# A change to a kernel

A Trainium2 kernel in Tile for eight cores. Each change is traced through the code before it is run; then its result is given, and at the end why.

## The reference

~~~python
import math
import jax, jax.numpy as jnp
from jax import lax
import numpy as np
D_MODEL = 1024
BATCH = 1
SEQ = 1024
DEPTH = 1
PLE_DIM = 256
D_POOL = D_MODEL // 2
POOL_WINDOWS = (2, 4, 8, 16)
N_POOL_GROUPS = len(POOL_WINDOWS)
POOL_GROUP_DIM = D_POOL // N_POOL_GROUPS
SB_HEADS = 8
SB_HEAD_DIM = 64
D_SB = SB_HEADS * SB_HEAD_DIM
Q_BLOCK = 128
D_FF = ((8 * D_MODEL // 3 + 255) // 256) * 256
D_IN = D_POOL + 3 * D_SB + 2 * D_MODEL
RMS_EPS = 1e-6
kernel_name = "hybrid_pool_stickbreaking_gated_block"
def rms_norm(x, gain):
    xf = x.astype(jnp.float32)
    inv = lax.rsqrt(jnp.mean(xf * xf, axis=-1, keepdims=True) + RMS_EPS)
    return (xf * inv * gain.astype(jnp.float32)).astype(x.dtype)
def pool_mixer(u, w_pool, pool_scale):
    B, S, _ = u.shape
    uf = u.astype(jnp.float32)
    csum = jnp.cumsum(uf, axis=1)
    t = jnp.arange(S, dtype=jnp.int32)
    outs = []
    for g, w in enumerate(POOL_WINDOWS):
        sl = slice(g * POOL_GROUP_DIM, (g + 1) * POOL_GROUP_DIM)
        cg = csum[..., sl]
        prev = jnp.pad(cg, ((0, 0), (w, 0), (0, 0)))[:, :S]
        count = jnp.minimum(t + 1, w).astype(jnp.float32)[None, :, None]
        outs.append((cg - prev) / count - uf[..., sl])
    pooled = jnp.stack(outs, axis=2).astype(u.dtype)
    mixed = jnp.einsum('bsgc,gcd->bsgd', pooled, w_pool).reshape(B, S, D_POOL)
    return mixed * pool_scale
def stick_breaking_attention(q, k, v):
    B, H, S, dh = q.shape
    n_blk = S // Q_BLOCK
    scale = 1.0 / math.sqrt(dh)
    q_blocks = q.reshape(B, H, n_blk, Q_BLOCK, dh).transpose(2, 0, 1, 3, 4)
    starts = jnp.arange(n_blk, dtype=jnp.int32) * Q_BLOCK
    k_pos = jnp.arange(S, dtype=jnp.int32)
    def one_block(args):
        q_i, start = args
        z = jnp.einsum('bhqd,bhkd->bhqk', q_i, k).astype(jnp.float32) * scale
        t_pos = start + jnp.arange(Q_BLOCK, dtype=jnp.int32)
        mask = k_pos[None, :] < t_pos[:, None]
        log_fail = jnp.where(mask, jax.nn.log_sigmoid(-z), 0.0)
        suffix = lax.cumsum(log_fail, axis=3, reverse=True) - log_fail
        a = jnp.where(mask, jnp.exp(jax.nn.log_sigmoid(z) + suffix), 0.0)
        return jnp.einsum('bhqk,bhkd->bhqd', a.astype(v.dtype), v)
    out = lax.map(one_block, (q_blocks, starts))
    return out.transpose(1, 2, 0, 3, 4).reshape(B, H, S, dh)
def setup_float32(seed: int = 0) -> dict:
    key = jax.random.key(0)
    ks = jax.random.split(key, 20)
    f32 = jnp.float32
    def nrm(k, shape, fan_in):
        return jax.random.normal(k, shape, f32) * (fan_in ** -0.5)
    def gain(k, shape):
        return jnp.ones(shape, f32) + 0.02 * jax.random.normal(k, shape, f32)
    return {
        "x": jax.random.normal(ks[0], (BATCH, SEQ, D_MODEL), f32),
        "p": jax.random.normal(ks[1], (DEPTH, BATCH, SEQ, PLE_DIM), f32),
        "norm_mix": gain(ks[2], (DEPTH, D_MODEL)),
        "w_in": nrm(ks[3], (DEPTH, D_MODEL, D_IN), D_MODEL),
        "w_pool": nrm(ks[4], (DEPTH, N_POOL_GROUPS, POOL_GROUP_DIM, POOL_GROUP_DIM), POOL_GROUP_DIM),
        "pool_scale": gain(ks[5], (DEPTH, D_POOL)),
        "w_branch_a": nrm(ks[6], (DEPTH, D_POOL, D_MODEL), D_POOL),
        "w_branch_b": nrm(ks[7], (DEPTH, D_SB, D_MODEL), D_SB),
        "w_out": nrm(ks[8], (DEPTH, D_MODEL, D_MODEL), D_MODEL),
        "norm_ffn": gain(ks[9], (DEPTH, D_MODEL)),
        "w_ffn_gate": nrm(ks[10], (DEPTH, D_MODEL, D_FF), D_MODEL),
        "w_ffn_up": nrm(ks[11], (DEPTH, D_MODEL, D_FF), D_MODEL),
        "w_ffn_down": nrm(ks[12], (DEPTH, D_FF, D_MODEL), D_FF),
        "norm_ple": gain(ks[13], (DEPTH, D_MODEL)),
        "w_ple_gate": nrm(ks[14], (DEPTH, D_MODEL, D_MODEL), D_MODEL),
        "w_ple_proj": nrm(ks[15], (DEPTH, PLE_DIM, D_MODEL), PLE_DIM),
        "norm_final": gain(ks[16], (D_MODEL,)),
    }
def reference_float32(x, p, norm_mix, w_in, w_pool, pool_scale, w_branch_a, w_branch_b, w_out,
              norm_ffn, w_ffn_gate, w_ffn_up, w_ffn_down, norm_ple, w_ple_gate, w_ple_proj,
              norm_final):
    B, S, _ = x.shape
    split_at = [D_POOL, D_POOL + D_SB, D_POOL + 2 * D_SB, D_POOL + 3 * D_SB,
                D_POOL + 3 * D_SB + D_MODEL]
    for i in range(DEPTH):
        h = rms_norm(x, norm_mix[i])
        proj = h @ w_in[i]
        u_pool, q, k, v, g_a, g_b = jnp.split(proj, split_at, axis=-1)
        y_a = pool_mixer(u_pool, w_pool[i], pool_scale[i])
        to_heads = lambda t: t.reshape(B, S, SB_HEADS, SB_HEAD_DIM).transpose(0, 2, 1, 3)
        y_b = stick_breaking_attention(to_heads(q), to_heads(k), to_heads(v))
        y_b = y_b.transpose(0, 2, 1, 3).reshape(B, S, D_SB)
        merged = (jax.nn.sigmoid(g_a) * (y_a @ w_branch_a[i])
                  + jax.nn.sigmoid(g_b) * (y_b @ w_branch_b[i]))
        x = x + merged @ w_out[i]
        h = rms_norm(x, norm_ffn[i])
        x = x + (jax.nn.silu(h @ w_ffn_gate[i]) * (h @ w_ffn_up[i])) @ w_ffn_down[i]
        gate = jax.nn.sigmoid(rms_norm(x, norm_ple[i]) @ w_ple_gate[i])
        x = x + gate * (p[i] @ w_ple_proj[i])
    return rms_norm(x, norm_final)
_drawn_inputs = setup_float32
def setup_float32(seed=0):
    import zlib
    import numpy as np
    out = dict(_drawn_inputs(seed))
    spreads = {}
    factors = {'norm_mix': 4.624,
     'pool_scale': 6.54,
     'norm_ffn': 14.136,
     'norm_ple': 200.0,
     'norm_final': 23.438,
     'w_ple_gate': 23.144,
     'p': 8.0,
     'w_ple_proj': 8.0}
    for name, (base, spread) in spreads.items():
        noise = np.random.default_rng([zlib.crc32(name.encode()), seed]).standard_normal(out[name].shape)
        drawn = base * np.exp(spread * noise) if base else spread * noise
        out[name] = __import__('jax').numpy.asarray(drawn.astype(out[name].dtype))
    for name, factor in factors.items():
        out[name] = (out[name] * factor).astype(out[name].dtype)
    return out
def setup_inputs():
    return {k: jnp.asarray(v).astype(jnp.bfloat16) for k, v in setup_float32(0).items()}
def reference(**inputs):
    out = reference_float32(**{k: v.astype(jnp.float32) for k, v in inputs.items()})
    return jax.tree.map(lambda v: v.astype(jnp.bfloat16), out)
~~~

## The kernel

This version passes the check below. Parts that the changes do not touch are left out, as marked.

~~~python
from contextlib import nullcontext
from concourse import mybir
import concourse.bass as bass
from concourse.libnrt import PhysicalAddress, logical_to_physical_core_id
from concourse.replica_groups import get_dma_mask_from_physical
BF = mybir.dt.bfloat16
F16 = mybir.dt.float16
F32 = mybir.dt.float32
AF = mybir.ActivationFunctionType
OP = mybir.AluOpType
GROUPS = [list(range(8))]
CORES = ("core_a", "core_b", "hbm")
WINDOWS = (2, 4, 8, 16)
NEG = -1.0e30
EPS = 1e-6
NW = 16
WARM, WARM2A, WARM2 = 8, 3, 1
CHUNKS = ((0, 1), (1, 2), (2, 4), (4, 6), (6, 8))
NCH = len(CHUNKS)
CHUNK = {k: (i, k - lo) for i, (lo, hi) in enumerate(CHUNKS) for k in range(lo, hi)}
SEM_SG, SEM_Y, SEM_H2, SEM_PART, SEM_O, SEM_R, SEM_PART2, SEM_SGB, SEM_H = 0, 1, 2, 3, 4, 8, 9, 10, 11
SEM_PAIR, SEM_DIE = SEM_H + NCH, SEM_H + NCH + 2
ARRIVALS = ((SEM_PAIR, (1, 2), (0, 2)), (SEM_PAIR + 1, (1, 2), (2, 4)), (SEM_O, (4, 8), (0, 1)), (SEM_DIE, (2, 4), (0, 2)), (SEM_O + 1, (4, 8), (1, 2)),
            (SEM_DIE + 1, (2, 4), (2, 4)), (SEM_O + 2, (4, 8), (2, 3)), (SEM_O + 3, (4, 8), (3, 4)))
S2, S3 = 1.0 / 16, 1.0 / 256
def input_shard_spec():
    return {
        "x": (None, CORES, None),
        "p": (None, None, CORES, None),
        "w_ffn_gate": (None, None, "hbm"),
        "w_ffn_up": (None, None, "hbm"),
        "w_ffn_down": (None, "hbm", None),
    }
def rank_phys(arm, r):
    return logical_to_physical_core_id(arm.logical - arm.logical % 8 + r, arm.node_id_4)
def kernel(tc, ins, outs):
    nc = tc.nc
# ... lines 38 to 45 left out
    with tc.sbuf_pool(name="wts", bufs=1) as wp, \
# ... lines 47 to 49 left out
        def ps_z():
            return ps.tile([128, 1024], F32, name="z", tag="z", bufs=2)
        def ps_mm():
            return ps.tile([128, 512], F32, name="mm", tag="mm", bufs=2)
        def ps_tr():
            return ps.tile([128, 8, 128], BF, name="tr", tag="tr", bufs=1)
        def ps_av():
            return ps.tile([128, 512], F32, name="av", tag="av", bufs=1)
        def w4(shape, name):
            return wp.tile(shape, BF, name=name, tag="w4", bufs=NW)
        hA = [ap.tile([128, 9, hi - lo, 128], F16, name=f"hA{i}") for i, (lo, hi) in enumerate(CHUNKS)]
        sg_a = [ap.tile([128, 8, 128], F16, name=f"sg_a{i}") for i in range(2)]
        y_a8 = ap.tile([128, 8, 64], F16, name="y_a8")
        h2T = ap.tile([128, 2, 8, 128], F16, name="h2T")
        prcv = ap.tile([128, 1024], F16, name="prcv")
        o_all = ap.tile([128, 4, 8, 256], BF, name="o_all")
        Rt = ap.tile([128, 2, 128], F32, name="Rt")
        gv = cp.tile([32, 128], BF, name="gv")
        gv0 = cp.tile([32, 128], BF, name="gv0")
        nc.vector.memset(gv0[:], 0.0)
        nc.vector.memset(gv[:], 0.0)
        pid = nc.sync.partition_id()
        pidg = nc.gpsimd.partition_id()
        x_own = ap.tile([128, 1024], BF, name="x_own", tag="x2k", bufs=6)
        nc.sync.dma_start(out=x_own[:], in_=x_d)
        nc.sync.dma_start(out=gv0[0:8, :], in_=ins["norm_mix"].rearrange("o (c p) -> (o c) p", p=128))
        wu = [w4([128, 8, 256], f"wu{j}") for j in range(2)]
        nc.sync.dma_start(out=wu[0][:], in_=w_in[:, :, 0:256])
        wq = w4([128, 8, 3, 64], "wq")
        wgt = w4([128, 8, 2, 128], "wgt")
        for s in range(3):
            nc.sync.dma_start(out=wq[:, :, s, :], in_=w_in[:, :, bass.ds(pid * 64 + (512 + 512 * s), 64)])
        second = []
        def load(out, in_):
            second.append(nc.sync.dma_start(out=out, in_=in_))
        nc.sync.dma_start(out=gv[0:8, :], in_=ins["norm_mix"].rearrange("o (c p) -> (o c) p", p=128))
        nc.sync.dma_start(out=gv[8:16, :], in_=ins["norm_ffn"].rearrange("o (c p) -> (o c) p", p=128))
        nc.sync.dma_start(out=gv[16:24, :], in_=ins["norm_ple"].rearrange("o (c p) -> (o c) p", p=128))
        nc.sync.dma_start(out=gv[24:28, :], in_=ins["pool_scale"].rearrange("o (c p) -> (o c) p", p=128))
        def load_gate(s):
            load(wgt[:, :, s, :], w_in[:, :, bass.ds(pid * 128 + (2048 + 1024 * s), 128)])
        load_gate(1)
        load(wu[1][:], w_in[:, :, 256:512])
        load_gate(0)
        p_sb = ap.tile([128, 256], BF, name="p_sb")
        load(p_sb[:], p_d)
        wpool = wp.tile([128, 4, 128], BF, name="wpool")
# ... lines 97 to 107 left out
        def gate(load, trigger):
            tc.add_manual_dep(load.ins, trigger.ins.name,
                              mybir.DependencyInfo(mybir.DependencyClass.Sync, mybir.DependencyReason.DATA),
                              reason="loads behind the exchange")
        tick = cp.tile([1, 8], F32, name="tick")
        ticks = []
        def mark(trigger):
            with tc.issue_after(trigger.ins):
                ticks.append(nc.gpsimd.memset(tick[0:1, len(ticks):len(ticks) + 1], 0.0))
            return ticks[-1]
        wz = ap.tile([128, 1024], F32, name="wz", tag="f", bufs=3)
        nc.vector.memset(wz[:, 0:256], 0.0)
        warm = cp.tile([128, 1], F32, name="warm")
        nc.vector.memset(warm[:], 0.0)
        nc.scalar.activation(out=warm[:], in_=warm[:], func=AF.Sigmoid)
        wps = ps.tile([128, 512], F32, name="wps", tag="av", bufs=1)
        for i in range(WARM):
            nc.tensor.matmul(wps[:], lhsT=wz[:, 0:64].bitcast(BF), rhs=wz[:, 0:256].bitcast(BF), start=True, stop=True)
        id16 = cp.tile([128, 128], F16, name="id16")
        idb = cp.tile([128, 128], BF, name="idb")
        mhalf = cp.tile([128, 1], F32, name="mhalf")
# ... lines 129 to 131 left out
        for t in (id16, idb):
            nc.gpsimd.affine_select(out=t[:], in_=t[:], pattern=[[-1, 128]], compare_op=OP.not_equal,
                                    fill=1.0, base=0, channel_multiplier=1)
        flag = cp.tile([128, 8], F32, name="flag")
        cw = cp.tile([128, 4, 128], F32, name="cw")
        kT = ap.tile([128, 1024], BF, name="kT")
        qkT = ap.tile([128, 1024], BF, name="qkT")
        v16 = ap.tile([128, 8, 64], F16, name="v16")
        dv = ap.tile([128, 8, 64], F16, name="dv")
        dm = cp.tile([128, 128], F16, name="dm")
        em = cp.tile([128, 128], F16, name="em")
        lm = cp.tile([128, 128], F16, name="lm")
        for t in (dm, em, lm):
            nc.gpsimd.memset(t[:], 0.0)
        for t, pat, fill, base in ((dm, -1, 1.0, 1), (dm, -1, -1.0, 0), (em, -1, 1.0, -127), (lm, 0, 1.0, -127)):
            nc.gpsimd.affine_select(out=t[:], in_=t[:], pattern=[[pat, 128]], compare_op=OP.not_equal,
                                    fill=fill, base=base, channel_multiplier=1)
        junk = ap.tile([128, 1024], BF, name="junk", tag="junk")
        junkv = ap.tile([128, 512], BF, name="junkv")
        last_pow = [None]
        def rstd_of(ms, n, name):
            r = ap.tile([128, n], F32, name=name)
            last_pow[0] = nc.gpsimd.tensor_tensor(out=r[:], in0=ms, in1=mhalf[:, 0:n], op=OP.pow)
            return r
        with tc.collective(replica_groups=GROUPS, shared_outs=[*(t[:] for t in hA), sg_a[0][:], sg_a[1][:], y_a8[:], h2T[:], prcv[:], o_all[:], Rt[:]],
                           sems=15 + NCH) as cc:
            gT = cp.tile([128, 32], F32, name="gT")
            def gains():
                gps = ps.tile([128, 32], BF, name="gps", tag="tr", bufs=1)
                nc.tensor.transpose(gps[:], gv0[:], idb[0:32, 0:32])
                nc.vector.tensor_copy(out=gT[:], in_=gps[:])
            gains()
            ms = ap.tile([128, 2], F32, name="ms")
            mt = ap.tile([128, 1], F32, name="mt")
            nc.scalar.activation(out=junk[:, 0:512], in_=x_own[:, 0:512], func=AF.Square, scale=1.0 / 32, accum_out=ms[:, 0:1])
            nc.vector.scalar_tensor_tensor(out=junkv[:], in0=x_own[:, 512:1024], scalar=1.0 / 1024, in1=x_own[:, 512:1024],
                                           op0=OP.mult, op1=OP.mult, accum_out=mt[:])
            nc.vector.tensor_scalar(out=mt[:], in0=mt[:], scalar1=ms[:, 0:1], scalar2=EPS, op0=OP.add, op1=OP.add)
            rs = rstd_of(mt[:], 1, "rs")
            dg = ap.tile([128, 128], F16, name="dg")
            nc.vector.tensor_scalar(out=dg[:], in0=id16[:], scalar1=rs[:, 0:1], scalar2=None, op0=OP.mult)
            ho = [ap.tile([128, hi - lo, 128], F16, name=f"ho{i}") for i, (lo, hi) in enumerate(CHUNKS)]
            for i, (lo, hi) in enumerate(CHUNKS):
                z = ps_mm() if i in (2, 3) else ps_z()
                for k in range(hi - lo):
                    last = nc.tensor.matmul(z[:, k * 128:(k + 1) * 128], lhsT=x_own[:, (lo + k) * 128:(lo + k + 1) * 128], rhs=dg[:],
                                            start=True, stop=True)
                nc.vector.tensor_tensor(out=ho[i][:], in0=z[:, 0:(hi - lo) * 128].rearrange("p (k t) -> p k t", t=128),
                                        in1=gT[:, lo:hi].unsqueeze(2).to_broadcast([128, hi - lo, 128]), op=OP.mult)
            ue = ap.tile([128, 4, 144], F32, name="ue")
            ups = ps.tile([128, 2, 128], F32, name="ups", tag="tr", bufs=1)
            def dummies(last, n):
                for i in range(n):
                    with tc.issue_after(last.ins):
                        last = nc.tensor.matmul(wps[:], lhsT=wz[:, 0:64].bitcast(BF), rhs=wz[:, 0:256].bitcast(BF), start=True, stop=True)
                return last
            last = dummies(last, WARM2A)
            for k in range(8):
                for g in range(2):
                    with tc.issue_after(last.ins):
                        last = nc.tensor.matmul(ups[:, g, :], lhsT=wu[0][:, k, g * 128:(g + 1) * 128], rhs=ho[CHUNK[k][0]][:, CHUNK[k][1], :],
                                                start=(k == 0 and g == 0), stop=(k == 7), skip_group_check=True)
            nc.scalar.copy(out=ue[:, 0:2, 16:144], in_=ups[:])
            last = dummies(last, WARM2)
            gps2 = ps.tile([128, 32], BF, name="gps2", tag="z", bufs=2)
            with tc.issue_after(last.ins):
                last = nc.tensor.transpose(gps2[:], gv[:], idb[0:32, 0:32])
            gT2 = cp.tile([128, 32], F32, name="gT2")
            nc.scalar.copy(out=gT2[:], in_=gps2[:])
            nc.scalar.activation(out=gT2[:, 8:16], in_=gps2[:, 8:16], func=AF.Copy, scale=S2)
            nc.scalar.activation(out=gT2[:, 16:24], in_=gps2[:, 16:24], func=AF.Copy, scale=S3)
            incs = []
# ... lines 204 to 208 left out
            for i in range(NCH):
                cc.wait_inc(cc.sems[SEM_H + i], incs[i], acquire=[hA[i][:, 1:9]])
            for ld in second:
                gate(ld, h_mark)
            def hT(k, r0, r1):
                return hA[CHUNK[k][0]][:, r0 + 1:r1 + 1, CHUNK[k][1], :]
            nc.gpsimd.memset(kT[64:128, :], 0.0)
# ... lines 216 to 218 left out
            def qkv_mm(i, j):
                for k in range(*CHUNKS[i]):
                    if j != 1:
                        last = nc.tensor.matmul(qk[j // 2][:], lhsT=lq(k)[:, 0:128], rhs=hT(k, j * 2, j * 2 + 4),
                                         start=(k == 0), stop=(k == 7), skip_group_check=True)
                    else:
                        for r in range(8):
                            last = nc.tensor.matmul(vps[:, r * 64:(r + 1) * 64], lhsT=hT(k, r, r + 1).rearrange("p r t -> p (r t)"),
                                             rhs=lq(k)[:, 128:192], start=(k == 0 and r == 0), stop=(k == 7), skip_group_check=True)
                return last
            def qk_copy(j):
                sl = slice(j * 512, j * 512 + 512)
                nc.scalar.copy(out=qkT[:, sl], in_=qk[j][:])
                nc.vector.tensor_copy(out=kT[0:64, sl], in_=qkT[64:128, sl])
# ... lines 233 to 242 left out
            def pe(op, *args, **kw):
                with tc.issue_after(pe_last[0].ins) if pe_last[0] else nullcontext():
                    pe_last[0] = op(*args, **kw)
            def act(op, **kw):
                with tc.issue_after(act_last[0].ins) if act_last[0] else nullcontext():
                    act_last[0] = op(**kw)
                return act_last[0]
            def v_diff():
                nc.vector.tensor_copy(out=v16[:], in_=vps[:].rearrange("p (r d) -> p r d", r=8))
                dps = ps.tile([128, 512], F32, name="dps", tag="av", bufs=1)
                vf = v16[:].rearrange("p r d -> p (r d)")
                pe(nc.tensor.matmul, dps[:], lhsT=dm[:], rhs=vf, start=True, stop=False, skip_group_check=True)
                pe(nc.tensor.matmul, dps[:, 64:512], lhsT=em[:], rhs=vf[:, 0:448], start=False, stop=True, skip_group_check=True)
                act(nc.scalar.copy, out=dv[:], in_=dps[:].rearrange("p (r d) -> p r d", r=8))
            y_s = ap.tile([128, 8, 64], F16, name="y_s", tag="x2k", bufs=6)
            avs = {}
            zt, at = {}, {}
            def attn_z(b):
                n = (b + 1) * 128
                z = ps_z() if b > 3 or b < 2 else ps_mm()
                lhs = qkT[:, b * 128:(b + 1) * 128]
                for c0 in range(0, n, 512):
                    c1 = min(c0 + 512, n)
                    pe(nc.tensor.matmul, z[:, c0:c1], lhsT=lhs, rhs=kT[:, c0:c1], start=True, stop=True)
                zt[b] = z
            aT_done, aTs = {}, {}
            def attn_a(b, cuts=()):
                n = (b + 1) * 128
                z = zt[b]
                f = ap.tile([128, 1024], F32, name="f", tag="f", bufs=3)
                P = ap.tile([128, 1024], F16, name="Pa", tag="P", bufs=4)
# ... lines 274 to 283 left out
            def attn_t(b, lo=0, hi=None):
                hi = hi or b + 1
                if lo or hi == b + 1:
                    aTs[b] = ap.tile([128, 8, 128], F16, name="aT", tag="aT", bufs=2)
                if b == 6 or (b == 7 and lo):
                    tr = ps.tile([128, 8, 128], F16, name="trz", tag="z", bufs=2)
                else:
                    tr = ps.tile([128, 8, 128], F16, name="trp", tag="tr", bufs=1)
# ... lines 292 to 295 left out
                else:
                    act(nc.scalar.copy, out=aTs[b][:, lo:hi, :], in_=tr[:, lo:hi, :])
            def attn_y(b, lo=0, hi=None):
                hi = hi or b + 1
                if b == 0:
                    avs[0] = ps_av()
                o = avs[0][:, b * 64:(b + 1) * 64]
                if hi == b + 1:
                    pe(nc.tensor.matmul, o, lhsT=lm[:], rhs=v16[:, b, :], start=True, stop=False, skip_group_check=True)
                for j in range(lo, hi):
                    pe(nc.tensor.matmul, o, lhsT=aTs[b][:, j, :], rhs=dv[:, j, :], start=False, stop=(lo == 0 and j == hi - 1),
                       skip_group_check=True)
            hx = ap.tile([128, 8, 144], F16, name="hx")
            def own_h():
                for i in range(NCH):
                    sl = slice(*CHUNKS[i])
                    nc.gpsimd.tensor_copy(out=hx[:, sl, 16:144], in_=ho[i][:])
                    nc.gpsimd.memset(hA[i][:, 0, :, 112:128], 0.0)
                    nc.gpsimd.tensor_copy(out=hx[:, sl, 0:16].unsqueeze(1), in_=hA[i][:, bass.ds(pidg, 1), :, 112:128])
            rec = ap.tile([128, 4, 128], F32, name="rec")
            def counts():
                nc.gpsimd.memset(flag[:], 0.0)
                nc.gpsimd.memset(flag[:, 0:1], 1.0)
                nc.gpsimd.memset(cw[:], 0.0)
                for g, w in enumerate(WINDOWS):
                    for t in range(w - 1):
                        nc.gpsimd.memset(cw[:, g, t:t + 1], 1.0 / (t + 1) - 1.0 / w)
                first = ap.tile([128, 1], F32, name="first")
                nc.gpsimd.tensor_copy(out=first[:], in_=flag[:, bass.ds(pidg, 1)])
                for g, w in enumerate(WINDOWS):
                    nc.gpsimd.tensor_scalar(out=rec[:, g, :], in0=cw[:, g, :], scalar1=first[:, 0:1], scalar2=1.0 / w,
                                            op0=OP.mult, op1=OP.add)
            with tc.issue_after(h_sent.ins):
                own_h()
                counts()
                ones16 = cp.tile([128, 128], F16, name="ones16")
                nc.gpsimd.memset(ones16[:], 1.0)
            sg_s = [ap.tile([128, 8, 128], F16, name=f"sg_s{i}", tag=f"sg_s{i}") for i in range(2)]
            def gates(s, h, hook=None):
                mm = ps_mm()
                for k in range(8):
                    pe(nc.tensor.matmul, mm[:], lhsT=wgt[:, k, s, :], rhs=hT(k, h * 4, h * 4 + 4), start=(k == 0), stop=(k == 7))
                    if hook and k == 3:
                        hook()
                    yield 0.26
                act(nc.scalar.activation, out=sg_s[s][:, h * 4:h * 4 + 4, :], in_=mm[:].rearrange("p (r t) -> p r t", r=4), func=AF.Sigmoid)
            def pool_u():
                mm = ps_mm()
                for g in range(4):
                    n = 16 if g < 2 else 144
                    c0 = g * 16 if g < 2 else 32 + (g - 2) * 144
                    for k in range(8):
                        pe(nc.tensor.matmul, mm[:, c0:c0 + n], lhsT=wu[g // 2][:, k, g % 2 * 128:g % 2 * 128 + 128], rhs=hx[:, k, 0:n],
                           start=(k == 0), stop=(k == 7))
                        yield 0.03 if g < 2 else 0.074
                act(nc.scalar.copy, out=ue[:, 0:2, 0:16], in_=mm[:, 0:32].rearrange("p (g t) -> p g t", g=2))
                act(nc.scalar.copy, out=ue[:, 2:4, :], in_=mm[:, 32:320].rearrange("p (g t) -> p g t", g=2))
            poolT = ap.tile([128, 4, 128], F16, name="poolT")
            def pool_sums():
                prev = ue
                for g, w in enumerate(WINDOWS):
                    s = ap.tile([128, 4, 144], F32, name=f"s{w}", tag="s" + str(g % 2), bufs=1)
                    lo, sh = w - 1, w // 2
                    nc.vector.tensor_tensor(out=s[:, g:4, lo:144], in0=prev[:, g:4, lo:144], in1=prev[:, g:4, lo - sh:144 - sh], op=OP.add)
                    nc.vector.tensor_tensor(out=rec[:, g, :], in0=s[:, g, 16:144], in1=rec[:, g, :], op=OP.mult)
                    prev = s
                nc.vector.tensor_tensor(out=poolT[:], in0=rec[:], in1=ue[:, :, 16:144], op=OP.subtract)
            yaT = ap.tile([128, 4, 128], F16, name="yaT")
            def y_a():
                mm = ps_mm()
                for g in range(4):
                    pe(nc.tensor.matmul, mm[:, g * 128:(g + 1) * 128], lhsT=wpool[:, g, :], rhs=poolT[:, g, :], start=True, stop=True)
                for g in range(4):
                    nc.scalar.activation(out=yaT[:, g, :], in_=mm[:, g * 128:(g + 1) * 128], func=AF.Copy, scale=gT2[:, 24 + g:25 + g])
            def branch_a(j):
                mm = ps_z()
                for c in range(4):
                    for k in range(4):
                        last = nc.tensor.matmul(mm[:, c * 128:(c + 1) * 128], lhsT=wba[k // 2][:, k % 2, (j * 4 + c) * 128:(j * 4 + c + 1) * 128],
                                                rhs=yaT[:, k, :], start=(k == 0), stop=(k == 3))
                return mm, last
            def p_transpose():
                tr = ps_tr()
                for c in range(2):
                    pe(nc.tensor.transpose, tr[:, c, :], p_sb[:, c * 128:(c + 1) * 128], idb[:])
                nc.scalar.copy(out=pT[:], in_=tr[:, 0:2, :])
            def ple_proj(pT):
                pp = ap.tile([128, 1024], F16, name="pp", tag="P", bufs=4)
                for j in range(2):
                    mm = ps_mm()
                    for k in range(2):
                        nc.tensor.matmul(mm[:], lhsT=pT[:, k, :], rhs=wpp[:, k, j * 512:(j + 1) * 512], start=(k == 0), stop=(k == 1))
                    nc.scalar.copy(out=pp[:, j * 512:(j + 1) * 512], in_=mm[:])
                return pp
            def work():
                yield from gates(1, 0)
                yield from pool_u()
                yield from gates(1, 1)
                yield from gates(0, 0)
            rest = work()
            def fill(t):
                while t > 0.03:
                    t -= next(rest, t)
# ... lines 399 to 443 left out
            with tc.issue_after(aT_done[7].ins):
                pool_sums()
            def send_gate(s, sem):
                inc = cc.remote_dma_broadcast_einops(sg_a[s][:], sg_s[s][:], remote_sem=cc.sems[sem], rearrange="R p S f -> S p R f")
                sent = mark(cc.last_trigger)
                cc.wait_inc(cc.sems[sem], inc, acquire=[sg_a[s][:]])
                return sent
            cc.wait_inc(cc.sems[SEM_Y], i0, acquire=[y_a8[:]])
            gb_sent = send_gate(1, SEM_SGB)
            gate(nc.sync.dma_start(out=wo[2][:], in_=w_out[:, 4:6]), gb_sent)
            ybT = ap.tile([128, 4, 128], F16, name="ybT")
            def y_b():
                tr = ps.tile([128, 4, 128], F16, name="try", tag="tr", bufs=1)
                for c in range(4):
                    pe(nc.tensor.transpose, tr[:, c, :], y_a8[:, c * 2:c * 2 + 2, :].rearrange("p r d -> p (r d)"), id16[:])
                nc.vector.tensor_copy(out=ybT[:], in_=tr[:])
            pT = ap.tile([128, 2, 128], BF, name="pT")
# ... lines 461 to 466 left out
            ma = [ap.tile([128, 4, 128], F16, name=f"ma{j}", tag="sg_s1" if j else "sg_s0") for j in range(2)]
# ... lines 468 to 489 left out
            gfin = cp.tile([128, 1024], BF, name="gfin")
            late.append((gfin[:], ins["norm_final"][:].unsqueeze(0).to_broadcast([128, 1024])))
            mT = ap.tile([128, 8, 128], F16, name="mT", tag="x2k", bufs=6)
            mb = ap.tile([128, 8, 128], F16, name="mb", tag="sl", bufs=2)
# ... lines 494 to 503 left out
            for j in range(2):
                with tc.issue_after(last.ins):
                    z, last = branch_a(j)
                for c in range(0, 4, 2):
                    cs = slice(j * 4 + c, j * 4 + c + 2)
                    with tc.issue_after(merged.ins) if merged else nullcontext():
                        nc.vector.tensor_tensor(out=ma[j][:, c:c + 2], in0=z[:, c * 128:c * 128 + 256].rearrange("p (c t) -> p c t", c=2),
                                                in1=sg_a[0][:, cs, :], op=OP.mult)
                    merged = nc.vector.tensor_tensor(out=mT[:, cs, :], in0=mb[:, cs, :], in1=ma[j][:, c:c + 2], op=OP.add)
            halves = [slice(0, 512), slice(512, 1024)]
            PIECES = ((0, 512), (512, 768), (768, 1024))
            x1h = ap.tile([128, 1024], F16, name="x1h", tag="x2k", bufs=6)
            ss2 = ap.tile([128, 3], F32, name="ss2")
# ... lines 517 to 521 left out
            actT = ap.tile([128, 11, 2, 128], BF, name="actT")
            z01 = [ps_z(), ps_z()]
            def ffn_own(ks):
                for k in ks:
                    for j in range(2):
                        for s, wt in enumerate((wfg[j], wfu[j])):
                            for c in range(2):
                                c0 = s * 512 + c * 256
                                nc.tensor.matmul(z01[j][:, c0:c0 + 128], lhsT=wt[:, k, c * 128:(c + 1) * 128], rhs=h2T[:, 0, k, :],
                                                 start=(k == 0 and c == 0), stop=(k == 7), skip_group_check=True)
            def ffn_mm(z, j, o, first=False):
                for s, wt in enumerate((wfg[j], wfu[j])):
                    for c in range(2 if j < 5 else 1):
                        for k in range(8):
                            c0 = s * 512 + c * 256 + o * 128
                            nc.tensor.matmul(z[:, c0:c0 + 128], lhsT=wt[:, k, c * 128:(c + 1) * 128], rhs=h2T[:, o, k, :],
                                             start=(k == 0 and not first), stop=(k == 7), skip_group_check=True)
            trt = {}
            def norm_piece(xh, j, g0, dst):
                lo, hi = PIECES[j]
                c0, c1 = lo // 128, hi // 128
                tr = ps.tile([128, 4, 128], F16, name="tr16", tag="tr" if j != 1 else "av", bufs=1)
                for c in range(c0, c1):
                    nc.tensor.transpose(tr[:, c - c0, :], xh[:, c * 128:(c + 1) * 128], id16[:])
                g = gT2[:, g0 + c0:g0 + c1].unsqueeze(2).to_broadcast([128, c1 - c0, 128])
                return nc.vector.tensor_tensor(out=dst[:, c0:c1, :], in0=tr[:, 0:c1 - c0, :], in1=g, op=OP.mult)
            for j, (z, (lo, hi)) in enumerate(zip(zs, PIECES)):
                nc.vector.tensor_tensor(out=x1h[:, lo:hi], in0=z[:, 0:hi - lo], in1=x_own[:, lo:hi], op=OP.add)
                nc.scalar.activation(out=junk[:, lo:hi], in_=x1h[:, lo:hi], func=AF.Square, scale=1.0 / 32, accum_out=ss2[:, j:j + 1])
                h_out = norm_piece(x1h, j, 8, h2T[:, 0])
            pp = ple_proj(pT)
            ffn_own(range(5))
            last_sum = [None]
            def rstd3(ss, name, last=2):
                mid = 3 - last
                t = ap.tile([128, 1], F32, name=name + "_t")
                nc.vector.tensor_scalar(out=t[:], in0=ss[:, 0:1], scalar1=ss[:, mid:mid + 1], scalar2=EPS, op0=OP.add, op1=OP.add)
                last_sum[0] = nc.vector.tensor_tensor(out=t[:], in0=t[:], in1=ss[:, last:last + 1], op=OP.add)
                return rstd_of(t[:], 1, name + "_r")
            r2 = rstd3(ss2, "n2")
            d2 = ap.tile([128, 128], F16, name="d2")
            nc.vector.tensor_scalar(out=d2[:], in0=id16[:], scalar1=r2[:, 0:1], scalar2=1.0 / S2, op0=OP.mult, op1=OP.mult)
            rp = ps.tile([128, 128], F32, name="rp", tag="tr", bufs=1)
            nc.tensor.matmul(rp[:], lhsT=ones16[:], rhs=d2[:], start=True, stop=True)
            ffn_own(range(5, 8))
            r_out = nc.scalar.copy(out=Rt[:, 0], in_=rp[:])
            for arm in tc.SwitchCoreId([mybir.EngineType.Pool]):
                phys = rank_phys(arm, (arm.logical % 8) ^ 1)
                pa = PhysicalAddress.from_phys(phys, node_id=arm.node_id_4)
                mask = get_dma_mask_from_physical(arm.pa.phys, phys)
                for buf, sem in ((h2T, SEM_H2), (Rt, SEM_R)):
                    cc.remote_dma(buf[:, 1], buf[:, 0], remote_sem=cc.sems[sem], pid=pa.pnc, routing_id=pa.rid, dma_engine_mask=mask)
                cc.wait_inc(cc.sems[SEM_H2], bin(mask).count("1"), acquire=[h2T[:, 1]])
                cc.wait_inc(cc.sems[SEM_R], bin(mask).count("1"), acquire=[Rt[:, 1]])
            for i, (dst, src) in enumerate(late):
                ld = nc.sync.dma_start(out=dst, in_=src)
                if i in (0, 1, len(late) - 1):
                    gate(ld, r_out if i else h_out)
            def ffn_act(z, j):
                nch = 2 if j < 5 else 1
                w = nch * 256
                r = Rt[:].rearrange("p o t -> p (o t)").unsqueeze(1).to_broadcast([128, nch, 256])
                v = lambda t, c0: t[:, c0:c0 + w].rearrange("p (c t) -> p c t", c=nch)
                gs = ap.tile([128, 512], F32, name="gs", tag="sl", bufs=2)
                us = ap.tile([128, 512], F32, name="us", tag="us", bufs=2)
                nc.vector.tensor_tensor(out=v(gs, 0), in0=v(z, 0), in1=r, op=OP.mult)
                nc.scalar.activation(out=gs[:, 0:w], in_=gs[:, 0:w], func=AF.Silu)
                nc.vector.tensor_tensor(out=v(us, 0), in0=v(z, 512), in1=r, op=OP.mult)
                eng = nc.gpsimd if j < 5 else nc.vector
                eng.tensor_tensor(out=actT[:, j * 2:j * 2 + nch].rearrange("p c o t -> p (c o t)"), in0=us[:, 0:w],
                                  in1=gs[:, 0:w], op=OP.mult)
            for j in range(6):
                z = z01[j] if j < 2 else ps_z()
                if j >= 2:
                    ffn_mm(z, j, 0)
                ffn_mm(z, j, 1, first=j < 2)
                ffn_act(z, j)
            nc.scalar.activation(out=warm[:], in_=actT[:, 10, 0, 0:1], func=AF.Sigmoid)
            def down(z, o, lo, hi):
                for k in range(11):
                    nc.tensor.matmul(z[:, 0:hi - lo], lhsT=actT[:, k, o, :], rhs=wfd[k // 2][:, k % 2, lo:hi], start=(k == 0), stop=(k == 10))
            psend = ap.tile([128, 1024], F16, name="psend")
            for j, sl in enumerate(halves):
                z = ps_mm()
                down(z, 1, sl.start, sl.stop)
                (nc.vector.tensor_copy if j else nc.scalar.copy)(out=psend[:, sl], in_=z[:])
            for arm in tc.SwitchCoreId([mybir.EngineType.Pool]):
                phys = rank_phys(arm, (arm.logical % 8) ^ 1)
                pa = PhysicalAddress.from_phys(phys, node_id=arm.node_id_4)
                mask = get_dma_mask_from_physical(arm.pa.phys, phys)
                for sl, sem in zip(halves, (SEM_PART, SEM_PART2)):
                    cc.remote_dma(prcv[:, sl], psend[:, sl], remote_sem=cc.sems[sem], pid=pa.pnc, routing_id=pa.rid, dma_engine_mask=mask)
                for sl, sem in zip(halves, (SEM_PART, SEM_PART2)):
                    cc.wait_inc(cc.sems[sem], bin(mask).count("1"), acquire=[prcv[:, sl]])
            s12 = ap.tile([128, 1024], F16, name="s12", tag="f", bufs=3)
            x2h = ap.tile([128, 1024], F16, name="x2h", tag="x2k", bufs=6)
            ss3 = ap.tile([128, 3], F32, name="ss3")
            h3T = ap.tile([128, 8, 128], F16, name="h3T")
            zd = [ps_z(), ps_z(), ps_av()]
            zp = [ps_mm(), ps_mm(), ps_z()]
            PP = ((0, 512), (512, 896), (896, 1024))
            def ple_mm(j, ks):
                lo, hi = PP[j]
                for k in ks:
                    nc.tensor.matmul(zp[j][:, 0:hi - lo], lhsT=h3T[:, k, :], rhs=wpg[k // 2][:, k % 2, lo:hi], start=(k == 0), stop=(k == 7))
            for sl in halves:
                nc.vector.tensor_tensor(out=s12[:, sl], in0=prcv[:, sl], in1=x1h[:, sl], op=OP.add)
            down(zd[0], 0, *PIECES[0])
            down(zd[1], 0, *PIECES[1])
            for j, (z, (lo, hi)) in enumerate(zip(zd, PIECES)):
                if j == 1:
                    down(zd[2], 0, *PIECES[2])
                nc.vector.tensor_tensor(out=x2h[:, lo:hi], in0=z[:, 0:hi - lo], in1=s12[:, lo:hi], op=OP.add)
                nc.scalar.activation(out=junk[:, lo:hi], in_=x2h[:, lo:hi], func=AF.Square, scale=1.0 / 32, accum_out=ss3[:, j:j + 1])
                norm_piece(x2h, j, 16, h3T)
            for i in range(3):
                ple_mm(i, range(8))
            r3 = rstd3(ss3, "n3")
            r3s = ap.tile([128, 1], F32, name="r3s")
            nc.gpsimd.tensor_scalar(out=r3s[:], in0=r3[:], scalar1=1.0 / S3, scalar2=1.0, op0=OP.mult, op1=OP.mult)
            x3 = ap.tile([128, 1024], F16, name="x3", tag="f", bufs=3)
            x3g = ap.tile([128, 1024], F16, name="x3g", tag="P", bufs=4)
            ss4 = ap.tile([128, 3], F32, name="ss4")
            gts = []
            for j, (lo, hi) in enumerate(PP):
                gt = ap.tile([128, 512], F16, name="gt", tag="sl" if j < 2 else "us", bufs=2)
                gts.append(gt[:, 0:hi - lo])
                last = nc.scalar.activation(out=gts[j], in_=zp[j][:, 0:hi - lo], func=AF.Sigmoid, scale=r3s[:, 0:1])
            for j, (lo, hi) in enumerate(PP):
                sl = slice(lo, hi)
                nc.vector.tensor_tensor(out=gts[j], in0=gts[j], in1=pp[:, sl], op=OP.mult)
                nc.vector.tensor_tensor(out=x3[:, sl], in0=gts[j], in1=x2h[:, sl], op=OP.add)
                if j < 2:
                    with tc.issue_after(last.ins):
                        nc.scalar.activation(out=junk[:, sl], in_=x3[:, sl], func=AF.Square, scale=1.0 / 32, accum_out=ss4[:, j:j + 1])
                else:
                    last = nc.vector.scalar_tensor_tensor(out=junkv[:, 0:hi - lo], in0=x3[:, sl], scalar=1.0 / 1024, in1=x3[:, sl],
                                                   op0=OP.mult, op1=OP.mult, accum_out=ss4[:, j:j + 1])
            r4 = rstd3(ss4, "n4", 1)
            with tc.issue_after(last_sum[0].ins):
                for lo, hi in PP:
                    nc.vector.tensor_tensor(out=x3g[:, lo:hi], in0=x3[:, lo:hi], in1=gfin[:, lo:hi], op=OP.mult)
            o_s = ap.tile([128, 1024], BF, name="o_s", tag="x2k", bufs=6)
            for h in range(4):
                sl = slice(h * 256, h * 256 + 256)
                if h % 2 == 0:
                    nc.vector.tensor_scalar(out=o_s[:, sl], in0=x3g[:, sl], scalar1=r4[:, 0:1], scalar2=None, op0=OP.mult)
                else:
                    nc.scalar.activation(out=o_s[:, sl], in_=x3g[:, sl], func=AF.Copy, scale=r4[:, 0:1])
            for arm in tc.SwitchCoreId([mybir.EngineType.Pool, mybir.EngineType.SP]):
                r = arm.logical % 8
                if r == 0:
                    nc.sync.dma_start(out=out[0, 0:128, :], in_=o_s[:])
                    for sem, (r0, r1), (h0, h1) in ARRIVALS:
                        n = (h1 - h0) * sum(bin(get_dma_mask_from_physical(rank_phys(arm, q), arm.pa.phys)).count("1") for q in range(r0, r1))
                        cc.wait_inc(cc.sems[sem], n, acquire=[o_all[:, h0:h1, r0:r1]])
                        dst = out[0, 128 * r0:128 * r1, 256 * h0:256 * h1]
                        for h in range(h0, h1) if r1 - r0 > 1 and h1 - h0 > 1 else (None,):
                            if h is not None:
                                nc.sync.dma_start(out=out[0, 128 * r0:128 * r1, 256 * h:256 * h + 256].rearrange("(r p) f -> p r f", p=128),
                                                  in_=o_all[:, h, r0:r1, :])
                            elif r1 - r0 == 1:
                                nc.sync.dma_start(out=dst.rearrange("p (h f) -> p h f", f=256), in_=o_all[:, h0:h1, r0, :])
                            else:
                                nc.sync.dma_start(out=dst.rearrange("(r p) f -> p r f", p=128), in_=o_all[:, h0, r0:r1, :])
                else:
                    phys = rank_phys(arm, 0)
                    pa = PhysicalAddress.from_phys(phys, node_id=arm.node_id_4)
                    for h in range(4):
                        sem = next(a[0] for a in ARRIVALS if a[1][0] <= r < a[1][1] and a[2][0] <= h < a[2][1])
                        cc.remote_dma(o_all[:, h, r], o_s[:, h * 256:h * 256 + 256], remote_sem=cc.sems[sem], pid=pa.pnc,
                                      routing_id=pa.rid, dma_engine_mask=get_dma_mask_from_physical(arm.pa.phys, phys))
~~~

## The check

Each version is built for the chip and then run in the instruction-level simulator with its race detector on. The run must end, and the outputs must be finite and agree with the reference within bounds. A version can fail by a data race, a semaphore race, a deadlock, NaN or inf, wrong values, a read of memory that it has not written, or a refusal by the build. The simulator fills memory that was never written with NaN and refuses most reads of bytes that still belong to an earlier tile. Tile gives a tile its slot at its first write; tiles of one tag take their slots in the order in which the code first writes them, while other ready work may be reordered; a deadlock over slots is found when the kernel is built.

## Change 1, to the kernel above

~~~diff
--- before.py
+++ after.py
@@ -20,8 +20,7 @@
 CHUNK = {k: (i, k - lo) for i, (lo, hi) in enumerate(CHUNKS) for k in range(lo, hi)}
 SEM_SG, SEM_Y, SEM_H2, SEM_PART, SEM_O, SEM_R, SEM_PART2, SEM_SGB, SEM_H = 0, 1, 2, 3, 4, 8, 9, 10, 11
 SEM_PAIR, SEM_DIE = SEM_H + NCH, SEM_H + NCH + 2
-ARRIVALS = ((SEM_PAIR, (1, 2), (0, 2)), (SEM_PAIR + 1, (1, 2), (2, 4)), (SEM_O, (4, 8), (0, 1)), (SEM_DIE, (2, 4), (0, 2)), (SEM_O + 1, (4, 8), (1, 2)),
-            (SEM_DIE + 1, (2, 4), (2, 4)), (SEM_O + 2, (4, 8), (2, 3)), (SEM_O + 3, (4, 8), (3, 4)))
+SEM_FAR, SEM_C2, SEM_C3 = SEM_O, SEM_O + 1, SEM_O + 2
 S2, S3 = 1.0 / 16, 1.0 / 256
 def input_shard_spec():
     return {
@@ -62,7 +61,9 @@
         y_a8 = ap.tile([128, 8, 64], F16, name="y_a8")
         h2T = ap.tile([128, 2, 8, 128], F16, name="h2T")
         prcv = ap.tile([128, 1024], F16, name="prcv")
-        o_all = ap.tile([128, 4, 8, 256], BF, name="o_all")
+        o_all = ap.tile([128, 4, 7, 256], BF, name="o_all")
+        o_far = ap.tile([128, 4, 512], F16, name="o_far")
+        o_c2 = ap.tile([128, 4, 258], BF, name="o_c2")
         Rt = ap.tile([128, 2, 128], F32, name="Rt")
         gv = cp.tile([32, 128], BF, name="gv")
         gv0 = cp.tile([32, 128], BF, name="gv0")
@@ -149,11 +150,11 @@
         junk = ap.tile([128, 1024], BF, name="junk", tag="junk")
         junkv = ap.tile([128, 512], BF, name="junkv")
         last_pow = [None]
-        def rstd_of(ms, n, name):
-            r = ap.tile([128, n], F32, name=name)
+        def rstd_of(ms, n, name, out=None):
+            r = ap.tile([128, n], F32, name=name) if out is None else out
             last_pow[0] = nc.gpsimd.tensor_tensor(out=r[:], in0=ms, in1=mhalf[:, 0:n], op=OP.pow)
             return r
-        with tc.collective(replica_groups=GROUPS, shared_outs=[*(t[:] for t in hA), sg_a[0][:], sg_a[1][:], y_a8[:], h2T[:], prcv[:], o_all[:], Rt[:]],
+        with tc.collective(replica_groups=GROUPS, shared_outs=[*(t[:] for t in hA), sg_a[0][:], sg_a[1][:], y_a8[:], h2T[:], prcv[:], o_all[:], o_far[:], o_c2[:], Rt[:]],
                            sems=15 + NCH) as cc:
             gT = cp.tile([128, 32], F32, name="gT")
             def gains():
@@ -552,12 +553,12 @@
             pp = ple_proj(pT)
             ffn_own(range(5))
             last_sum = [None]
-            def rstd3(ss, name, last=2):
+            def rstd3(ss, name, last=2, out=None):
                 mid = 3 - last
                 t = ap.tile([128, 1], F32, name=name + "_t")
                 nc.vector.tensor_scalar(out=t[:], in0=ss[:, 0:1], scalar1=ss[:, mid:mid + 1], scalar2=EPS, op0=OP.add, op1=OP.add)
                 last_sum[0] = nc.vector.tensor_tensor(out=t[:], in0=t[:], in1=ss[:, last:last + 1], op=OP.add)
-                return rstd_of(t[:], 1, name + "_r")
+                return rstd_of(t[:], 1, name + "_r", out)
             r2 = rstd3(ss2, "n2")
             d2 = ap.tile([128, 128], F16, name="d2")
             nc.vector.tensor_scalar(out=d2[:], in0=id16[:], scalar1=r2[:, 0:1], scalar2=1.0 / S2, op0=OP.mult, op1=OP.mult)
@@ -651,43 +652,78 @@
                 sl = slice(lo, hi)
                 nc.vector.tensor_tensor(out=gts[j], in0=gts[j], in1=pp[:, sl], op=OP.mult)
                 nc.vector.tensor_tensor(out=x3[:, sl], in0=gts[j], in1=x2h[:, sl], op=OP.add)
+                if j == 0:
+                    nc.gpsimd.tensor_tensor(out=x3g[:, sl], in0=x3[:, sl], in1=gfin[:, sl], op=OP.mult)
                 if j < 2:
                     with tc.issue_after(last.ins):
                         nc.scalar.activation(out=junk[:, sl], in_=x3[:, sl], func=AF.Square, scale=1.0 / 32, accum_out=ss4[:, j:j + 1])
                 else:
                     last = nc.vector.scalar_tensor_tensor(out=junkv[:, 0:hi - lo], in0=x3[:, sl], scalar=1.0 / 1024, in1=x3[:, sl],
                                                    op0=OP.mult, op1=OP.mult, accum_out=ss4[:, j:j + 1])
-            r4 = rstd3(ss4, "n4", 1)
+            for arm in tc.SwitchCoreId([mybir.EngineType.Pool]):
+                r = arm.logical % 8
+                if r >= 4:
+                    phys = rank_phys(arm, 0)
+                    pa = PhysicalAddress.from_phys(phys, node_id=arm.node_id_4)
+                    cc.remote_dma(o_far[:, r - 4], x3g[:, 0:512], remote_sem=cc.sems[SEM_FAR], pid=pa.pnc, routing_id=pa.rid,
+                                  dma_engine_mask=get_dma_mask_from_physical(arm.pa.phys, phys))
+            o_s = ap.tile([128, 1026], BF, name="o_s")
+            r4 = o_s[:, 768:770].bitcast(F32)
+            rstd3(ss4, "n4", 1, r4)
             with tc.issue_after(last_sum[0].ins):
-                for lo, hi in PP:
+                for lo, hi in PP[1:]:
                     nc.vector.tensor_tensor(out=x3g[:, lo:hi], in0=x3[:, lo:hi], in1=gfin[:, lo:hi], op=OP.mult)
-            o_s = ap.tile([128, 1024], BF, name="o_s", tag="x2k", bufs=6)
-            for h in range(4):
-                sl = slice(h * 256, h * 256 + 256)
+            quarter = [o_s[:, c:c + 256] for c in (0, 256, 512, 770)]
+            for h in (2, 3, 0, 1):
+                src = x3g[:, h * 256:h * 256 + 256]
                 if h % 2 == 0:
-                    nc.vector.tensor_scalar(out=o_s[:, sl], in0=x3g[:, sl], scalar1=r4[:, 0:1], scalar2=None, op0=OP.mult)
+                    nc.vector.tensor_scalar(out=quarter[h], in0=src, scalar1=r4, scalar2=None, op0=OP.mult)
                 else:
-                    nc.scalar.activation(out=o_s[:, sl], in_=x3g[:, sl], func=AF.Copy, scale=r4[:, 0:1])
-            for arm in tc.SwitchCoreId([mybir.EngineType.Pool, mybir.EngineType.SP]):
+                    nc.scalar.activation(out=quarter[h], in_=src, func=AF.Copy, scale=r4)
+            for arm in tc.SwitchCoreId([mybir.EngineType.Pool, mybir.EngineType.SP, mybir.EngineType.DVE, mybir.EngineType.Activation]):
                 r = arm.logical % 8
                 if r == 0:
-                    nc.sync.dma_start(out=out[0, 0:128, :], in_=o_s[:])
-                    for sem, (r0, r1), (h0, h1) in ARRIVALS:
-                        n = (h1 - h0) * sum(bin(get_dma_mask_from_physical(rank_phys(arm, q), arm.pa.phys)).count("1") for q in range(r0, r1))
-                        cc.wait_inc(cc.sems[sem], n, acquire=[o_all[:, h0:h1, r0:r1]])
-                        dst = out[0, 128 * r0:128 * r1, 256 * h0:256 * h1]
-                        for h in range(h0, h1) if r1 - r0 > 1 and h1 - h0 > 1 else (None,):
-                            if h is not None:
-                                nc.sync.dma_start(out=out[0, 128 * r0:128 * r1, 256 * h:256 * h + 256].rearrange("(r p) f -> p r f", p=128),
-                                                  in_=o_all[:, h, r0:r1, :])
-                            elif r1 - r0 == 1:
-                                nc.sync.dma_start(out=dst.rearrange("p (h f) -> p h f", f=256), in_=o_all[:, h0:h1, r0, :])
-                            else:
-                                nc.sync.dma_start(out=dst.rearrange("(r p) f -> p r f", p=128), in_=o_all[:, h0, r0:r1, :])
+                    def arrived(sem, r0, r1, sends, bufs):
+                        n = sends * sum(bin(get_dma_mask_from_physical(rank_phys(arm, q), arm.pa.phys)).count("1") for q in range(r0, r1))
+                        cc.wait_inc(cc.sems[sem], n, acquire=bufs)
+                    def store(r0, r1, c0, c1, src):
+                        nc.sync.dma_start(out=out[0, 128 * r0:128 * r1, c0:c1].rearrange("(r p) f -> p r f", p=128), in_=src)
+                    nc.sync.dma_start(out=out[0, 0:128, 512:768], in_=quarter[2])
+                    nc.sync.dma_start(out=out[0, 0:128, 768:1024], in_=quarter[3])
+                    nc.sync.dma_start(out=out[0, 0:128, 0:512], in_=o_s[:, 0:512])
+                    for i, (h0, h1) in enumerate(((0, 2), (2, 4))):
+                        arrived(SEM_PAIR + i, 1, 2, 2, [o_all[:, h0:h1, 0]])
+                        nc.sync.dma_start(out=out[0, 128:256, 256 * h0:256 * h1].rearrange("p (h f) -> p h f", f=256), in_=o_all[:, h0:h1, 0, :])
+                    arrived(SEM_C2, 4, 8, 1, [o_c2[:]])
+                    store(4, 8, 512, 768, o_c2[:, :, 0:256])
+                    arrived(SEM_DIE, 2, 4, 2, [o_all[:, 0:2, 1:3]])
+                    for h in range(2):
+                        store(2, 4, 256 * h, 256 * h + 256, o_all[:, h, 1:3, :])
+                    arrived(SEM_FAR, 4, 8, 1, [o_far[:]])
+                    for q in range(4):
+                        dst = o_all[:, 0:2, 3 + q, :]
+                        src = o_far[:, q].rearrange("p (h f) -> p h f", h=2)
+                        s = o_c2[:, q, 256:258].bitcast(F32)
+                        if q < 3:
+                            nc.vector.tensor_scalar(out=dst, in0=src, scalar1=s, scalar2=None, op0=OP.mult)
+                        else:
+                            nc.scalar.activation(out=dst, in_=src, func=AF.Copy, scale=s)
+                    arrived(SEM_DIE + 1, 2, 4, 2, [o_all[:, 2:4, 1:3]])
+                    arrived(SEM_C3, 4, 8, 1, [o_all[:, 3, 3:7]])
+                    store(4, 8, 0, 256, o_all[:, 0, 3:7, :])
+                    store(4, 8, 256, 512, o_all[:, 1, 3:7, :])
+                    for h in range(2, 4):
+                        store(2, 4, 256 * h, 256 * h + 256, o_all[:, h, 1:3, :])
+                    store(4, 8, 768, 1024, o_all[:, 3, 3:7, :])
                 else:
                     phys = rank_phys(arm, 0)
                     pa = PhysicalAddress.from_phys(phys, node_id=arm.node_id_4)
-                    for h in range(4):
-                        sem = next(a[0] for a in ARRIVALS if a[1][0] <= r < a[1][1] and a[2][0] <= h < a[2][1])
-                        cc.remote_dma(o_all[:, h, r], o_s[:, h * 256:h * 256 + 256], remote_sem=cc.sems[sem], pid=pa.pnc,
-                                      routing_id=pa.rid, dma_engine_mask=get_dma_mask_from_physical(arm.pa.phys, phys))
+                    def send(dst, src, sem):
+                        cc.remote_dma(dst, src, remote_sem=cc.sems[sem], pid=pa.pnc, routing_id=pa.rid,
+                                      dma_engine_mask=get_dma_mask_from_physical(arm.pa.phys, phys))
+                    if r >= 4:
+                        send(o_c2[:, r - 4], o_s[:, 512:770], SEM_C2)
+                        send(o_all[:, 3, r - 1], quarter[3], SEM_C3)
+                    else:
+                        for h in (0, 1, 2, 3):
+                            send(o_all[:, h, r - 1], quarter[h], (SEM_PAIR if r == 1 else SEM_DIE) + h // 2)
~~~

### Trace

**1. Hunks in order.**
- `ARRIVALS` is replaced by `SEM_FAR, SEM_C2, SEM_C3` = semaphores 4, 5, 6.
- `o_all` shrinks to [128,4,7,256] BF. `o_far` [128,4,512] F16 and `o_c2` [128,4,258] BF are new, and both join `shared_outs`.
- `rstd_of` and `rstd3` take an optional `out`.
- `x3g[:, 0:512]` is now multiplied on gpsimd at j == 0. Vector does only `PP[1:]`.
- A new Pool switch makes ranks 4 to 7 send `x3g[:, 0:512]` to `o_far`.
- `o_s` leaves tag `x2k`, has 1026 columns, and holds `r4` in columns 768:770.
- The quarters are computed in order 2, 3, 0, 1.
- The last switch gains DVE and Activation. Core 0 scales the far half itself.

**2. Semaphore counts.** With NCH = 5, `SEM_H` is 11..15, `SEM_PAIR` 16, 17 and `SEM_DIE` 18, 19; `sems` = 20, so 19 is the last index.
- Rank 1 sends h = 0, 1 on 16 and h = 2, 3 on 17. Core 0 waits for `sends` = 2 from q = 1.
- Ranks 2 and 3 send h = 0, 1 on 18 and h = 2, 3 on 19. The waits are 2 times masks over q = 2, 3.
- Ranks 4 to 7 each send once on 4, 5 and 6. The waits use `sends` = 1 over q = 4..7.

Can one wait be met by different increments? Each semaphore has one wait, for the full total of all its senders, so no partial mixture satisfies it. 4 to 6 have no other user in the printed code.

**3. Removed waits.** The eight old arrivals go; seven new ones replace them. Every buffer stored was acquired first: `o_all[:, 0:2, 0]`, `o_all[:, 2:4, 0]`, `o_c2`, `o_all[:, 0:2, 1:3]`, `o_far`, `o_all[:, 2:4, 1:3]`, `o_all[:, 3, 3:7]`. The parts `o_all[:, 0:2, 3:7]` are not acquired; are they written? The q loop writes slots 3..6 locally from `o_far`, before the two stores, and Tile orders those. `o_all[:, 2, 3:7]` is never written and never read, since columns 512:768 of those ranks come from `o_c2`.

**4. Indices.**
- Rank r = 1 sends to index 0, r = 3 to index 2; r = 4 sends `o_all[:, 3, 3]`, r = 7 `o_all[:, 3, 6]`. Index 6 is the last of 7.
- `o_far[:, r - 4]` is [128,512], as is `x3g[:, 0:512]`, both F16.
- `o_c2[:, r - 4]` is [128,258]; `o_s[:, 512:770]` has 258 columns.
- Rows: rank 4+q sits at slot 3+q, and `store(4, 8, ...)` writes row blocks 4..7 from slots 3..6, which matches.

All 1024 columns are covered: rank 0 by 512:768, 768:1024 and 0:512; rank 1 by two halves; ranks 2, 3 by four quarters; ranks 4..7 by quarters 0, 1 (scaled), 2 (`o_c2`) and 3.

**5. Do local and remote writes to `o_all` collide?** Core 0's DVE and ACT write h = 0, 1 at slots 3..6. Remote writers touch h = 0..3 at slots 0..2 and h = 3 at slots 3..6. The bytes are disjoint.

**6. Bitcast and alignment.** `o_s[:, 768:770]` begins at byte 1536, rows are 2052 bytes, both multiples of 4. `o_c2[:, q, 256:258]` begins at 516q + 512: 512, 1028, 1544, 2060, all multiples of 4. Each becomes [128,1] F32. The Trainium skill asks a start at a multiple of the element size, which holds. The pow on gpsimd writes that SBUF column; `r[:]` on an access pattern is a plain full index. Is `r4` overwritten by a quarter? Quarters use columns 0:768 and 770:1026, so no.

**7. Moved write of `x3g`.** Gpsimd reads `x3[:, 0:512]`, just written by vector, and `gfin`, loaded through `late`. All operands are in SBUF. The send reads columns 0:512; later vector writes start at 512, and nothing rewrites 0:512. `x3g` is the last `P` tile after `pp`, so the earlier first write takes a slot that only old `Pa` tiles need to release. Those consumers finished long before the FFN.

**8. Deadlock.** Ranks 4 to 7 send without awaiting core 0. Core 0's Pool waits in one order, but a later-waited semaphore simply accumulates. DVE and ACT inside the arm depend on the FAR and C2 waits, both issued before the q loop. Ranks 0..3 have an empty arm in the new Pool switch; nothing later depends on work there. No cycle shows.

**9. Values.** Core 0 computes x3g·r4 with the sender's F32 scale and F16 source, the same product and the same bf16 rounding as before. The scale is shipped before `o_c2` is acquired by core 0's wait, and `quarter[2]` and `r4` share one send whose source Tile tracks.

**10. NaN on the way?** `r4` travels as two bf16 elements. Its low half can have an all-ones bf16 exponent by chance: about 1 in 256, over 512 values, so roughly two such patterns. A same-dtype copy moves raw bytes, and the only arithmetic reader views them as F32, which is finite. Only a finiteness check on DMA payloads could object; no printed line shows one. The stores take `o_c2[:, :, 0:256]`, so the output excludes them.

**11. Space.** Growth is 4096 + 2064 + 2052 − 2048 = 6164 bytes, less the dropped `n4_r`. Printed tiles, counted by slot: `w4` 65536, `hA` 18432, `o_all` formerly 16384, `x2k` and `f` 12288 each, `P` 8192, and the remainder, come to about 205 to 207 thousand bytes before the change. The new total lands near 213 thousand, against about 208 KiB = 212992. Padding and `attn_a`'s left-out lines prevent an exact sum, so a refusal is possible but unproved. Keeping `o_s` out of the six `x2k` slots and trimming `o_all` limit the growth.

**12. Engine neighbours.** The last switch needs DVE and Activation because the q loop runs there, and both are listed. ACT uses Copy, which the Trainium skill says every table set contains. On Pool, `r4`'s pow follows the send switch and depends only on `ss4`.

**13. Weighing.** No certain fault was found. The riskiest new access is core 0's read of `o_c2[:, q, 256:258]` as a scale, closed by `arrived(SEM_C2, 4, 8, 1, [o_c2[:]])` ahead of it. Residual risks are space (H) and the raw scale bits seen as bf16 (E). The forecast is a pass with moderate confidence.

Verdict before the run: it passes the check (chance of passing: 66 in 100).

### Result

The version produced NaN or inf.

~~~text
concourse.bass_interp.WorkerFailure: Worker process crashed during simulation: 6 (exit code 1), 8 (exit code 1)
Worker 6 raised bass_rust.NonfiniteError: o_s_5845 has 1 nan elements, 0.0030281007751937986%
(The other workers' errors are in this exception's `raised`, and on stderr.)
~~~

## Trying a fix

Step 10 found it. The message's percentage is 1 in 33024 = 128 × 258, the shape of `o_s[:, 512:770]`, sent as BF with `r4`'s raw halves inside. Worker 6's payload held one bf16 NaN. An F32 view of both sides moves the same bytes as finite values.

~~~diff
--- before.py
+++ after.py
@@ -723,5 +723,5 @@
                                       dma_engine_mask=get_dma_mask_from_physical(arm.pa.phys, phys))
                     if r >= 4:
-                        send(o_c2[:, r - 4], o_s[:, 512:770], SEM_C2)
+                        send(o_c2[:, r - 4].bitcast(F32), o_s[:, 512:770].bitcast(F32), SEM_C2)
                         send(o_all[:, 3, r - 1], quarter[3], SEM_C3)
                     else:
~~~

Each F32 word of a finite bf16 pair takes its exponent from the high element, so it is finite, and so is `r4`. Offsets 1024 and 516(r - 4) bytes are multiples of 4, and 516 bytes make 129 words. Counts and space stay the same. The risks are a remote destination that refuses a bitcast view, or a fault in core 0's last arm that the crash hid. A pass is likelier than not. Chance of passing: 80 in 100.

The patched version passed the check.

The run confirms that every transfer now passes the finiteness test and that nothing behind it in core 0's last arm fails; the patched version was not run on a chip. The patch only quiets the check: it moves the same 516 bytes per row as before. It gives up no overlap and no part of the change. `send(o_c2[:, r - 4], ...)` is the one printed send that carries `r4`, so no other place needs mending.

## Why change 1 failed

The rule comes from the message: the simulator tests a transfer's operand for finiteness in the dtype of the view through which it is read, here bf16 for two columns that hold a float32. The half of a float32 with the low mantissa bits is nearly arbitrary, and a copy that names it as bf16 exposes it to that test.

Before the change `r4` was a float32 tile of its own, read locally, and the sends of `o_s` carried only bf16 results.

On a chip the copy would move the same raw bytes, and only `.bitcast(F32)` reads them arithmetically, so only the checker objects.

The trace in hindsight. Step 10 held the fault and dismissed it. It computed "roughly two such patterns" correctly, then wrote "Only a finiteness check on DMA payloads could object; no printed line shows one." The check lists NaN or inf among the failures, so a payload read as bf16 was in scope; the operand dtype in `send(o_c2[:, r - 4], o_s[:, 512:770], SEM_C2)` against the bitcast that defines `r4` was enough. Step 13 then ranked this as a residual risk although step 10 expected about two hits.

Step 8 speaks of core 0's Pool waiting "in one order". By default `cc.wait_inc` executes nothing and holds no engine; later accesses to the acquired buffers wait. The conclusion of no cycle stands.

The refusal that step 11 feared did not come: the failing version was built and reached the simulator, and the patched version keeps every tile's size. Step 11 is wrong, though, that keeping `o_s` out of the six `x2k` slots limits the growth. The six slots stay for the other `x2k` tiles, so the separate `o_s` adds 2052 bytes per partition, as the step's own sum counts; the smaller `o_all` and the dropped `n4_r` take bytes off.

To carry over. When a change packs a float32 beside bf16 data and sends both under one bf16 view, count how many halves can read as NaN, because this simulator tests a transfer's operand in the dtype of the view through which it is read. Viewing the whole payload as float32 keeps every element finite here.
